# A layer with latent attention, convolution, gated merge and normalised output

A Trainium2 kernel in Tile, and a series of changes to it. Each change is traced through the code, then its result is given.

The kernel computes one layer over S = 256 tokens of width D = 2048: latent attention with H = 16 heads, a three-tap convolution over tokens, two gated square projections, and an output projection with a row norm and a residual. Weights come as units in the order of `plan`: `load_raw` brings a unit into a `raw` tile, `split_unit` cuts it into an F32R part `hi` and a remainder `lo`, and `take` keeps this a few units ahead of use, with three slots each for the tags `raw`, `whi` and `wlo`. `product` forms a product from three TensorE matmuls into a PSUM bank, and ScalarE and VectorE read the banks out. `gate_block` handles three pairs of blocks per gate matrix part with seven products each, using token sums held in `xs`. Matmuls and the other instructions marked with `keep_in_program_order` are kept in program order; elsewhere the tracked reads and writes of each tile give the order, and a slot passes to the next tile of its tag when all accessors of the earlier tile are done.

## The inputs

The reference program's inputs, by name, type and shape:

~~~text
x: float32 [1, 256, 2048]
positions: int32 [1, 256]
pre_norm_g: float32 [2048]
w_in: float32 [2048, 15424]
q_a_norm_g: float32 [512]
w_q_b: float32 [512, 3072]
kv_a_norm_g: float32 [512]
w_kv_b: float32 [512, 4096]
conv_w: float32 [3, 2048]
w_o_mla: float32 [2048, 2048]
w_o_conv: float32 [2048, 2048]
w_out: float32 [2048, 2048]
post_norm_g: float32 [2048]
~~~

## The kernel

This version passes the check below. Parts that the changes do not touch are left out, as marked.

~~~python
import math
from contextlib import ExitStack
import numpy as np
import concourse.bass as bass
import concourse.tile as tile
from concourse import mybir
from concourse._compat import with_exitstack
from concourse.masks import make_causal_mask, make_identity
F32 = mybir.dt.float32
F32R = mybir.dt.float32r
I32 = mybir.dt.int32
AF = mybir.ActivationFunctionType
ALU = mybir.AluOpType
PSUM = bass.MemoryType.PSUM
P = 128
S = 256
NT = S // P
D = 2048
KD = D // P
H = 16
DN = 128
DR = 64
DV = 128
R = 512
KR = R // P
HG = 2
NG = H // HG
HV = 4
NV = H // HV
EPS = 1e-6
SCALE = 1.0 / math.sqrt(DN + DR)
MASKED = -3e38
UNIT = 2048
LINE = 32
HALF = UNIT // 2
SQ = S // 4
XW = S + R
PAIRS = 3
STEP = 4
PV = {}
# ... lines 41 to 47 left out
PV_N = _at
def _two_pi():
    from fractions import Fraction
    return Fraction("6.28318530717958647692528676655900576839433879875021164195")
# ... lines 52 to 62 left out
FINE = _parts_exact(9, 7)
COARSE = _parts_exact(16, 3)
_terms = [(2.0**29 * c, 0, c) for c in FINE] + [(2.0**14 * c, 1, c) for c in FINE]
TERMS = [(w, c) for m, w, c in sorted(_terms, reverse=True) if m > 2.0**-29]
@with_exitstack
def tile_layer(ctx: ExitStack, tc: tile.TileContext, xw, x, pos, pvec, post_g, wc, wz, wcv, wkr, wqk, wqr, wv, cwr, wsq, wg, out):
    nc = tc.nc
    def matmul(*a, **kw):
        return tc.keep_in_program_order(nc.tensor.matmul(*a, **kw))
    def transpose(*a):
        return tc.keep_in_program_order(nc.tensor.transpose(*a))
    const = ctx.enter_context(tc.tile_pool(name="const", bufs=1))
    top = ctx.enter_context(tc.tile_pool(name="top", bufs=1, side="right"))
    ssq = top.tile([P, NT, LINE // 2], F32, name="ssq")
    part = top.tile([P, LINE], F32, name="part")[:, :NT]
    row_s = [top.tile([P, LINE], F32, name=f"fss{t}")[:, :1] for t in range(NT)]
    row_r = [top.tile([P, LINE], F32, name=f"frr{t}")[:, :1] for t in range(NT)]
    top.tile([P, 184], F32, name="top_pad")
    wpool = ctx.enter_context(tc.tile_pool(name="wpool", bufs=1))
    psum = ctx.enter_context(tc.tile_pool(name="psum", bufs=1, space=PSUM))
    dram = ctx.enter_context(tc.tile_pool(name="dram", bufs=1, space=bass.MemoryType.DRAM))
    plan = []
    def add(ap, width=UNIT, kind="half"):
        plan.append((ap, width, kind))
        return len(plan) - 1
    u_qa = [add(xw[i], 2 * XW) for i in range(KD // 2)]
    u_ckv = [add(wc[k]) for k in range(4)]
# ... lines 90 to 92 left out
    for h in range(H):
        g, second = divmod(h, HG)
        if g + 1 < NG:
            made[h].append(("a" if second else "r", g + 1))
    first = [("a", 0), ("r", 0), ("v", 0)]
    order = []
    for h in range(H):
        if h % HV == 0:
            order += [("z", 4 * (h // HV) + i) for i in range(2)]
            order += [("v", h // HV)] if h else []
            order += [("z", 4 * (h // HV) + i) for i in range(2, 4)]
        order += (first if h == 0 else []) + [(h, 0), (h, 1), (h, 2)] + made[h] + [(h, 3)]
    for i, j in order:
        if i == "z":
            u_gate[j // 4][j % 4] = add(wz[j // 4, j % 4])
        elif i in ("a", "r", "v"):
            u_grp[i, j] = add({"a": wqk, "r": wqr, "v": wv}[i][j], R if i == "r" else UNIT)
        else:
            u_head[i][j] = add(wcv[i, j])
    kinds = gate_kinds()
    u_g = [[add(wg[n, b, i], kind=kinds[n, b][i][0]) for i in range(KD // 2)] for n in range(2) for b in range(2)]
    u_d = [[[add(wsq[n, c, k], kind="whole") for k in range(4)] for c in range(4)] for n in range(2)]
    out_order = [(c, k) for c in range(2) for k in range(3)] + [(0, 3), (1, 3)]
    out_order += [(c, k) for c in (2, 3) for k in range(4)]
    u_out = {ck: add(wsq[2, ck[0], ck[1]], kind="whole") for ck in out_order}
    by_dma = {u_d[n][c][k] for n in range(2) for c in range(4) for k in (1, 3)}
    raws, splits, early = {}, {}, {}
    done = {"raw": 0, "split": 0}
    def load_raw(i):
        ap, w, _ = plan[i]
        t = early.get(i)
        if t is None:
            t = wpool.tile([P, UNIT], F32, name=f"raw{i}", tag="raw", bufs=3)
        cuts = {0: (S, XW, 2 * XW), 1: (0, XW, 2 * XW), 2: (0, XW, 2 * XW)}.get(i, (0, w))
        for a, b in zip(cuts[:-1], cuts[1:]):
            nc.sync.dma_start(out=t[:, a:b], in_=ap[:, a:b])
        raws[i] = t
        if i == u_ckv[1]:
            tc.keep_in_program_order(nc.sync.dma_start(out=x_tok, in_=x))
    def slot(i, both=True):
        hi = wpool.tile([P, UNIT], F32R, name=f"whi{i}", tag="whi", bufs=3)
        return hi, wpool.tile([P, UNIT], F32R, name=f"wlo{i}", tag="wlo", bufs=3) if both else None
    def split_unit(i):
        t, (_, w, kind) = raws.pop(i), plan[i]
        if i == u_kr:
            t = t[:, :w].rearrange("p (k c) -> p k c", k=KD)
            both, parts = slot(i, False)[0], []
            for h in range(2):
                part = both[:, h * HALF : (h + 1) * HALF].rearrange("p (k j c) -> p k j c", k=KD // 2, j=2)
                split_act(part[:, :, 0], part[:, :, 1], t[:, h * KD // 2 : (h + 1) * KD // 2])
                parts.append(part.rearrange("p k j c -> p k (j c)"))
            splits[i] = parts
            return
        if i <= u_qa[-1]:
            hi, lo = slot(i)
            for j in range(2):
                k, o = 2 * i + j, j * XW
                src = x_first if k == 0 else t[:, o : o + S]
                split_scaled(x_both, src, k)
                split_act(hi[:, j * R : (j + 1) * R], lo[:, j * R : (j + 1) * R], t[:, o + S : o + XW], True)
            splits[i] = hi, lo
            return
        if u_out[3, 0] <= i < u_out[3, 3]:
            hi, lo = (op.tile([P, UNIT], F32R, name=f"w{o}{i}") for o in ("hi", "lo"))
        else:
            hi, lo = slot(i)
        if kind == "pair":
            splits[i] = split_pair(i, t, hi, lo)
            return
        if i in by_dma:
            nc.scalar.activation(hi[:, :], t[:, :], AF.Copy)
            nc.scalar.activation(lo[:, :], t[:, :], AF.Copy, scale=-1.0)
            nc.gpsimd.dma_start(out=lo[:, :], in_=plan[i][0].bitcast(F32R), accum_op=ALU.add)
            splits[i] = hi, lo
            return
        n = HALF if kind == "half" else UNIT
        for h in range(0, w, n):
            e = min(h + n, w)
            split_act(hi[:, h:e], lo[:, h:e], t[:, h:e])
        splits[i] = hi, lo
    def split_pair(i, t, hi, lo):
        raw = t[:, :].rearrange("p (b c) -> p b c", b=4)
        tf = d1.tile([P, 3, 512], F32, name=f"tf{i}", tag="tf", bufs=1)
        thi, tlo = (d1.tile([P, 3, 512], F32R, name=f"t{o}{i}", tag=f"t{o}", bufs=1) for o in ("hi", "lo"))
        tt = nc.vector.tensor_tensor
        tt(tf[:, :2], raw[:, 1:3], raw[:, 0:1].to_broadcast([P, 2, 512]), op=ALU.subtract)
        tt(raw[:, 0], raw[:, 2], tf[:, 0], op=ALU.add)
        tt(tf[:, 2], raw[:, 3], raw[:, 0], op=ALU.subtract)
        split_act(hi[:, :], lo[:, :], t[:, :])
        split_act(thi[:, :, :], tlo[:, :, :], tf[:, :, :])
        w = {}
        for n, b in ((6, 0), (1, 1), (3, 2), (2, 3)):
            w[n] = [a[:, b * 512 : (b + 1) * 512] for a in (hi, lo)]
        for n, b in ((5, 0), (7, 1), (4, 2)):
            w[n] = [a[:, b] for a in (thi, tlo)]
        return w
    def ahead(i, raw=3, split=1):
        while done["raw"] < min(i + raw, len(plan)):
            load_raw(done["raw"])
            done["raw"] += 1
        while done["split"] < min(i + 1 + split, len(plan)):
            while done["raw"] <= done["split"]:
                load_raw(done["raw"])
                done["raw"] += 1
            split_unit(done["split"])
            done["split"] += 1
    def take(i):
        far_ahead = u_d[0][0][0] <= i < u_out[3, 0]
        ahead(i, raw=3 + far_ahead, split=1 + far_ahead)
        parts = splits.pop(i)
        if isinstance(parts, dict):
            return parts
        def piece(j, n):
            return tuple(a[:, j * n : (j + 1) * n] for a in parts)
        return piece
    def bank(name, tag="mm", bufs=4):
        return psum.tile([P, 512], F32, name=name, tag=tag, bufs=bufs)
    def product(ps, a, b, first, last):
        (ah, al), (bh, bl) = a, b
        matmul(ps, ah, bh, start=first, stop=False)
        matmul(ps, ah, bl, start=False, stop=False)
        matmul(ps, al, bh, start=False, stop=last)
    def halves(blocks):
        for ps, w, both, first, _ in blocks:
            matmul(ps[:, :], w[0], both, start=first, stop=False)
        for ps, w, both, _, last in blocks:
            matmul(ps[:, :S], w[1], both[:, :S], start=False, stop=last)
    def split_act(hi, lo, src, keep=False):
        a = nc.scalar.activation(hi, src, AF.Copy)
        b = nc.vector.tensor_tensor(lo, src, hi.bitcast(F32), op=ALU.subtract)
        if keep:
            tc.keep_in_program_order(a)
            tc.keep_in_program_order(b)
    pv = const.tile([P, -(-PV_N // LINE) * LINE + S], F32, name="pv")
    nc.scalar.dma_start(out=pv[:, :], in_=pvec)
    x_first = pv[:, -(-PV_N // LINE) * LINE :]
    def col(name, k=0):
        o, _ = PV[name]
        return pv[:, o + k : o + k + 1]
    ident = const.tile([P, P], F32, name="ident")
    make_identity(nc, ident[:, :])
    ones = const.tile([P, P], F32, name="ones")
    nc.gpsimd.memset(ones[:, :], 1.0)
    mhalf = const.tile([P, 1], F32, name="mhalf")
    nc.gpsimd.memset(mhalf[:, :], -0.5)
    hpi = const.tile([P, 1], F32, name="hpi")
    nc.gpsimd.memset(hpi[:, :], math.pi / 2)
    warm = const.tile([P, 1], F32, name="warm")
    nc.scalar.activation(warm[:, :], mhalf[:, :], AF.Sigmoid)
    idle = bank("idle", tag="st", bufs=1)
    for _ in range(9):
        matmul(idle[:, :P], ones[:, :], ones[:, :], start=True, stop=True)
    const.tile([P, LINE - 8 + 112], F32, name="const_pad")
    cos_t = const.tile([P, S], F32, name="cos_t")
    sin_t = const.tile([P, S], F32, name="sin_t")
    r_x = const.tile([P, S], F32, name="r_x")
    r_both = const.tile([P, LINE], F32, name="r_both")
    r_col, r_sq = r_both[:, :NT], r_both[:, NT : 2 * NT]
    main = ctx.enter_context(ExitStack())
    hp = ctx.enter_context(tc.tile_pool(name="hp", bufs=1))
    x_both = hp.tile([P, KD, 2 * S], F32R, name="x_both")
    fstack = main.enter_context(ExitStack())
    fp = fstack.enter_context(tc.tile_pool(name="fp", bufs=1, side="right"))
    at_f = fp.tile([P, H, S], F32, name="at_f")
    cv_f = fp.tile([P, KD, S], F32, name="cv_f")
    bstack = main.enter_context(ExitStack())
    bp = bstack.enter_context(tc.tile_pool(name="bp", bufs=1, side="right"))
    qa = bp.tile([P, KR, 2 * S], F32R, name="qa")
    ckv = bp.tile([P, KR, 2 * S], F32R, name="ckv")
    kr = bp.tile([P, 2, S], F32R, name="kr")
    mask = bp.tile([P, 3 * P], F32, name="mask")
    nc.gpsimd.memset(mask[:, :], 0.0)
    for o in (0, 2 * P):
        make_causal_mask(nc, mask[:, o : o + P], mask_val=MASKED)
    lat_f = {n: at_f[:, 4 * i : 4 * i + 4, :].rearrange("p (t k) s -> p t (k s)", t=NT) for i, n in enumerate(("qa", "ckv"))}
    kr_f, kr_g = at_f[:, 8, :], at_f[:, 9, :]
    x_tok = cv_f[:, :, :].rearrange("p (t k) s -> p t (k s)", t=NT)
    n = 2 * XW // S
    for i, area in enumerate((cv_f[:, :n, :], cv_f[:, n : 2 * n, :], at_f[:, H - n :, :])):
        early[u_qa[3 + i]] = area.rearrange("p k s -> p (k s)")
    def temp(name, shape=(P, S), dt=F32, bufs=2, tag=None):
        tag, n = tag or name.rstrip("0123456789_"), shape[-1]
        if n % LINE == 0:
            return bp.tile(list(shape), dt, name=name, tag=tag, bufs=bufs)
        return bp.tile([P, -(-n // LINE) * LINE], dt, name=name, tag=tag, bufs=bufs)[:, :n]
    def turned(src, via, n):
        via = via[:, : P * n]
        v = via.rearrange("p (q k x) -> p q k x", q=4, k=n)
        nc.vector.transpose(v.rearrange("p q k x -> p k q x"), src)
        far = dram.tile([P, P * n], F32, name="far", tag=f"far{n}", bufs=4)
        def go():
            f = far[:, :].rearrange("(q y) (i m) -> i y q m", q=4, i=4)
            for i in range(4):
                m = via[32 * i : 32 * i + 32, :].rearrange("y (q m) -> y q m", q=4)
                tc.keep_in_program_order(nc.gpsimd.dma_start(out=f[i], in_=m))
        def come(dst):
            tc.keep_in_program_order(nc.gpsimd.dma_start(out=dst, in_=far[:, :]))
        return go, come
    def by_rows(t, n):
        return t.rearrange("p (i k x) -> p k i x", i=4, k=n)
    def quarters(t):
        return t.rearrange("p k (i x) -> p k i x", i=4)
    def split_scaled(dst, src, k):
        if k == 0:
            a = nc.vector.tensor_scalar(dst[:, k, :S], src, col("pre_g", k), None, op0=ALU.mult)
        else:
            a = nc.scalar.activation(dst[:, k, :S], src, AF.Copy, scale=col("pre_g", k))
        tc.keep_in_program_order(a)
        tc.keep_in_program_order(
            nc.vector.scalar_tensor_tensor(
                dst[:, k, S:], src, col("pre_g", k), dst[:, k, :S].bitcast(F32), op0=ALU.mult, op1=ALU.subtract
            )
        )
    def squares(name, chunks):
        ss = temp(f"ss_{name}", (P, NT), tag="rms_s")
        for t, (src, junk) in enumerate(chunks):
            a = nc.scalar.activation(junk, src, AF.Square, accum_out=ss[:, t : t + 1])
            if name == "x":
                tc.keep_in_program_order(a)
        return ss
    def inverse_root(r, v):
        tc.keep_in_program_order(
            nc.gpsimd.tensor_tensor(r, v, mhalf[:, :].to_broadcast([P, NT]), op=ALU.pow)
        )
# ... lines 317 to 328 left out
    def input_rows(dgs):
        rb = bank("rb", tag="st", bufs=1)
        for t in range(NT):
            matmul(rb[:, t * P : (t + 1) * P], ones[:, :], dgs[t][:, :], start=True, stop=True)
        nc.scalar.activation(r_x[:, :], rb[:, :S], AF.Copy)
    def whole(dst, ps):
        t = temp("half")
        nc.scalar.activation(t[:, :], ps[:, S:], AF.Copy)
        nc.vector.tensor_tensor(dst, ps[:, :S], t[:, :], op=ALU.add)
    def rows(dst):
        nc.vector.tensor_tensor(dst, dst, r_x[:, :], op=ALU.mult)
    def tables():
# ... lines 341 to 345 left out
        y, n1, n2, r = (temp(f"ta_{n}", (P, SQ), bufs=1) for n in "ymnr")
        def scale(*a, **kw):
            tc.keep_in_program_order(nc.gpsimd.tensor_scalar(*a, **kw))
        def minus(*a):
            tc.keep_in_program_order(nc.gpsimd.tensor_tensor(*a, op=ALU.subtract))
        tc.keep_in_program_order(nc.gpsimd.tensor_copy(y[:, :], pi[:, :]))
        scale(r[:, :], y[:, :], col("freq"), None, op0=ALU.mult)
        def less(r, n, c):
            scale(y[:, :], n[:, :], c, None, op0=ALU.mult)
            minus(r[:, :], r[:, :], y[:, :])
# ... lines 356 to 384 left out
    def rope(src, dst):
        a, b = temp("rp_a", bufs=1), temp("rp_b", bufs=1)
        nc.vector.tensor_tensor(a[:, :], src, cos_t[:, :], op=ALU.mult)
        for q in range(4):
            i, o = slice(32 * q, 32 * q + 32), slice(32 * (q ^ 1), 32 * (q ^ 1) + 32)
            nc.vector.tensor_tensor(b[o, :], src[i, :], sin_t[i, :], op=ALU.mult)
        nc.vector.tensor_tensor(dst, a[:, :], b[:, :], op=ALU.add)
    def latent_products(pss, k, w, wk):
        cols = [x_both[:, k, o : o + P] for o in (0, P, S, S + P)]
        wh, wl_ = w(wk, R)
        for i, ws, first, last in ((0, wh, True, False), (2, wh, False, False), (0, wl_, False, True)):
            for t in range(NT):
                matmul(
                    pss[t][:, :], cols[i + t], ws, start=first and k == 0, stop=last and k == KD - 1
                )
    def latent_norm(name, pss):
        f = lat_f[name]
        ss = squares(name, [(pss[t][:, :], f[:, t, :]) for t in range(NT)])
        v, r = temp(f"v_{name}", (P, NT), tag="rms_v"), temp(f"r_{name}", (P, NT), tag="rms_r")
        nc.vector.scalar_tensor_tensor(v[:, :], ss[:, :], 1.0 / R, r_sq[:, :], op0=ALU.mult, op1=ALU.mult)
        nc.vector.tensor_scalar(v[:, :], v[:, :], EPS, None, op0=ALU.add)
        inverse_root(r[:, :], v[:, :])
        nc.vector.tensor_tensor(r[:, :], r[:, :], r_col[:, :], op=ALU.mult)
        for t in range(NT):
            nc.scalar.activation(f[:, t, :], pss[t][:, :], AF.Copy, scale=r[:, t : t + 1])
    def latent_turn(name, both, g, tags):
        f = lat_f[name]
        for j2 in range(2):
# ... lines 413 to 453 left out
    def key_rope():
        rows(kr_f)
        rope(kr_f, kr_f)
        split_act(kr[:, 0, :], kr[:, 1, :], kr_f)
    def pair(name, shape, bufs=1):
        return [temp(f"{name}_{n}", shape, F32R, bufs, tag=f"{name}_{n}") for n in ("hi", "lo")]
    groups = {}
    def narrow(names, w, j, src):
        pss = [bank(n) for n in names]
        halves([
            (ps, w((j + i) * KR + k, P), src[:, k, :], k == 0, k == KR - 1)
            for i, ps in enumerate(pss) for k in range(KR)
        ])
        for ps in pss:
            f = temp("f")
            whole(f[:, :], ps)
            yield f
    def group_a(g):
        qn, kn = pair("qn", (P, HG, S)), temp("kn", (P, 2, HG, S), F32R, 1)
        w = take(u_grp["a", g])
        for n, src, hi, lo in (("qn", qa, qn[0], qn[1]), ("kn", ckv, kn[:, 0], kn[:, 1])):
            for j, f in enumerate(narrow([f"{n}{g}_{j}" for j in range(HG)], w, HG * (n == "kn"), src)):
                split_act(hi[:, j, :], lo[:, j, :], f[:, :])
        groups["a", g] = qn, kn
    def group_r(g):
        qr = temp("qr", (P, HG, S), F32R)
        (f,) = narrow([f"qr{g}"], take(u_grp["r", g]), 0, qa)
        rope(f[:, :], f[:, :])
        for j in range(HG):
            own, other = (slice(DR * i, DR * i + DR) for i in (j, 1 - j))
            split_act(qr[own, j, :], qr[other, j, :], f[own, :])
        groups["r", g] = qr
# ... lines 486 to 495 left out
    def make(i, j):
        {"a": group_a, "r": group_r, "v": group_v}[i](j)
    def scores(h):
        (qn, kn), qr = groups["a", h // HG], groups["r", h // HG]
        j = h % HG
        sc = bank(f"sc{h}", tag="st", bufs=1)
        t0, t1 = slice(0, P), slice(P, S)
        mm = matmul
        o = sc[:, :S].rearrange("p (i k) -> p i k", i=2)
        mm(o, qn[0][:, j, t0], kn[:, :, j, :P], start=True, stop=False)
        mm(sc[:, :P], qn[1][:, j, t0], kn[:, 0, j, :P], start=False, stop=False)
        mm(o, qr[:, j, t0], kr[:, :, :P], start=False, stop=True)
        o = sc[:, S:]
        product(o, [a[:, j, t1] for a in qn], [kn[:, i, j, :] for i in range(2)], True, False)
        for i in range(2):
            mm(o, qr[:, j, t1], kr[:, i, :], start=False, stop=i == 1)
        if h == 0:
            temp("pad", (P, 4 * LINE), bufs=1)
        p = temp("p", (P, 3 * P), bufs=2)
        half = temp("sc_half", (P, P), bufs=1)
        nc.scalar.activation(half[:, :], sc[:, P:S], AF.Copy)
        nc.vector.tensor_tensor(p[:, :P], sc[:, :P], half[:, :], op=ALU.add)
        nc.vector.tensor_tensor(p[:, :P], p[:, :P], mask[:, :P], op=ALU.add)
        nc.vector.tensor_tensor(p[:, P:], sc[:, S:], mask[:, P:], op=ALU.add)
        mx, sm, rs = temp("mx", (P, NT)), temp("sm", (P, NT)), temp("rs", (P, NT))
        nb = temp("nb", (P, NT))
        for t in range(NT):
            o = slice(t * P, (2 * t + 1) * P)
            nc.vector.reduce_max(mx[:, t : t + 1], p[:, o], axis=mybir.AxisListType.X)
        nc.vector.tensor_scalar(nb[:, :], mx[:, :], -SCALE, None, op0=ALU.mult)
        for t in range(NT):
            o = slice(t * P, (2 * t + 1) * P)
            nc.scalar.activation(
                p[:, o], p[:, o], AF.Exp, bias=nb[:, t : t + 1], scale=SCALE,
                accum_out=sm[:, t : t + 1],
            )
        nc.vector.reciprocal(rs[:, :], sm[:, :])
        for t in range(NT):
            o = slice(t * P, (2 * t + 1) * P)
            nc.vector.tensor_scalar(p[:, o], p[:, o], rs[:, t : t + 1], None, op0=ALU.mult)
        go, come = turned(p[:, :], temp("via", (P, 3 * P), bufs=1), 3)
        go()
        return p, lambda: come(p[:, :])
    def turn(p):
        pt = temp("pt", (P, 2, 3 * P), F32R, 1)
        hi, lo = (pt[:, j : j + 1, :].rearrange("p o (k q) -> p (o k) q", k=3) for j in range(2))
        split_act(quarters(hi), quarters(lo), by_rows(p[:, :], 3), True)
        return pt
    def values(h, pt):
        vv = groups["v", h // HV]
        j = h % HV
        o = bank(f"o{h}", tag="o", bufs=1)
        vs = slice(j * DV, (j + 1) * DV)
        both = o[:, :].rearrange("p (i q) -> p i q", i=2)
        mm = matmul
        mm(both, vv[0][:, 0, vs], pt[:, :, :S], start=True, stop=False)
        mm(o[:, :S], vv[1][:, 0, vs], pt[:, 0, :S], start=False, stop=False)
        mm(o[:, P:S], vv[1][:, 1, vs], pt[:, 0, S:], start=False, stop=False)
        mm(both[:, :, P:], vv[0][:, 1, vs], pt[:, :, S:], start=False, stop=True)
        at = at_t[:, h // HV, :, :].rearrange("p t (i k x) -> p t i k x", i=4, k=HV)[:, :, :, j, :]
        f = temp("f")
        whole(f[:, :], o)
        nc.vector.tensor_tensor(at, f[:, :].rearrange("p (t i x) -> p t i x", t=NT, i=4), at, op=ALU.mult)
    at_t = at_f[:, :, :].rearrange("p (v t k) s -> p v t (k s)", v=NV, t=NT)
    z_ps = {}
    def quarter(pss, w, i, between=None):
        for t in range(NT):
            if t and between:
                between()
            for k4 in range(4):
                k = 4 * i + k4
                a = [x_both[:, k, o + t * P : o + (t + 1) * P] for o in (0, S)]
                product(pss[t][:, :], a, w(k4, 512), k == 0, k == KD - 1)
    def gates(v, i, between=None):
        if i == 0:
            z_ps["now"] = [bank(f"z{v}_{t}") for t in range(NT)]
        quarter(z_ps["now"], take(u_gate[v][i]), i, between)
    def gates_done(v):
        for t in range(NT):
            ps, g, r = z_ps["now"][t], at_t[:, v, t, :], r_col[:, t : t + 1]
            nc.scalar.activation(g, ps[:, :], AF.Sigmoid, scale=r)
            nc.vector.scalar_tensor_tensor(g, ps[:, :], r, g, op0=ALU.mult, op1=ALU.mult)
    def gates_turn(v, t):
        g = at_t[:, v, t, :]
        go, come = turned(g, temp("cw", (P, 512), bufs=2), 4)
        go()
        return lambda: come(g)
    cv_t = cv_f[:, :, :].rearrange("p (j t k) s -> p j t (k s)", j=4, t=NT)
    cv_ps = {}
    def channels(h, i):
        if i == 0:
            cv_ps["now"] = [bank(f"cv{h}_{t}", tag="cv", bufs=2) for t in range(NT)]
        quarter(cv_ps["now"], take(u_head[h][i]), i)
        if i == 3:
            channels_done(*divmod(h, 4))
# ... lines 591 to 601 left out
    def channels_join(j, t):
        u, w = cv_t[:, j, t, :], cv_w[:, t, :]
        nc.vector.tensor_tensor(u, u, w, op=ALU.mult)
        via = temp("cw", (P, 512), bufs=2) if t else temp("mv2", (P, 512), bufs=1, tag="mv2x")
        go, come = turned(u, via, 4)
        go()
        return lambda: come(u)
    def taps(j, t):
        u, parts = cv_t[:, j, t, :], []
        def bring(dst, src):
            tc.keep_in_program_order(nc.gpsimd.dma_start(out=dst, in_=src))
        for d in (1, 2):
            m = temp(f"mv{d}", (P, 512), bufs=1, tag=f"mv{d}x")
            if t:
                bring(m[:d, :], cv_t[P - d :, j, 0, :])
            else:
                tc.keep_in_program_order(nc.gpsimd.memset(m[:d, :], 0.0))
            bring(m[d:, :], u[: P - d, :])
            parts.append(m[:, :])
        def tap(d):
            cw = temp("cw", (P, 512), bufs=2)
            bring(cw[:, :], cwr[2 - d : 3 - d, 512 * j : 512 * (j + 1)].to_broadcast([P, 512]))
            return cw
        def join(dst, a, b, op):
            tc.keep_in_program_order(nc.vector.tensor_tensor(dst, a, b, op=op))
        cws = [tap(d) for d in (1, 2)]
        yield
        for a, cw in zip(parts, cws):
            join(a, a, cw[:, :], ALU.mult)
        join(parts[0], parts[0], parts[1], ALU.add)
        cw = tap(0)
        yield
        join(u, u, cw[:, :], ALU.mult)
        join(u, u, parts[0], ALU.add)
        yield
    cv_w = bp.tile([P, NT, 512], F32, name="cv_w")
    tap, coming, ps_by_head = None, [], {}
    def arrive():
        coming.pop(0)()
    def score(h):
        ps_by_head[h], come = scores(h)
        coming.append(come)
    for h in range(H):
        v, at = divmod(h, HV)
        if at == 0:
            for i in range(4):
                if v == 0 and i == 1:
                    def turn_keys():
                        latent_turn("ckv", ckv, "kv_g", (("mm", 4), ("mm", 4)))
                        next(table_parts)
                    gates(v, i, turn_keys)
                else:
                    gates(v, i)
                if v == 0 and i == 0:
                    latent_turn("qa", qa, "q_g", (("st", 1), ("o", 1)))
                elif v == 0 and i == 2:
                    key_rope()
                elif v and i == 0:
                    arrive()
                    pt = turn(ps_by_head.pop(h - 1))
                elif v and i == 1:
                    values(h - 1, pt)
                    make("v", v)
                    next(tap)
# ... lines 666 to 676 left out
        if at == 0:
            coming.append(gates_turn(v, 0))
        else:
            pt = turn(ps_by_head.pop(h - 1))
        channels(h, 1)
        if at == 0:
            arrive()
            coming.append(gates_turn(v, 1))
        else:
            values(h - 1, pt)
        if h == H - 2:
            score(h + 1)
        if at == 2 or h == H - 1:
            next(tap)
        if at and h < H - 1:
            arrive()
        channels(h, 2)
        if at == 0:
            arrive()
            if v:
                coming.append(channels_join(v - 1, 0))
        if at == 2 or h == H - 1:
            next(tap)
        for i in made[h]:
            make(*i)
        if h == H - 1:
            pt = turn(ps_by_head.pop(h))
        channels(h, 3)
        if at == 0:
            while coming:
                arrive()
        if h == H - 2:
            arrive()
        if h == H - 1:
            values(h, pt)
        if at == 3:
            coming.append(channels_join(v, 1))
        if at == 1:
            tap = taps(v, 1)
            next(tap)
        elif at == 3 and h + 1 < H or h == H - 2:
            tap = taps(v, 0)
            next(tap)
    coming.append(channels_join(3, 0))
    while coming:
        arrive()
    bstack.close()
    sgp = main.enter_context(tc.tile_pool(name="sgp", bufs=1))
    sg = sgp.tile([P, 2, NT, D], F32, name="sg")
    dstack = main.enter_context(ExitStack())
    d1 = dstack.enter_context(tc.tile_pool(name="d1", bufs=1))
    at_both = m_both = x_both
    def split_turned(src, both, c, t):
        ks, ts = slice(4 * c, 4 * c + 4), slice(t * P, (t + 1) * P)
        lo = slice(t * P + S, (t + 1) * P + S)
        split_act(quarters(both[:, ks, ts]), quarters(both[:, ks, lo]), by_rows(src, 4), True)
    def split_branch(i):
        for t in range(NT):
            split_turned(at_t[:, i, t, :], at_both, i, t)
    def split_channels(i):
        j, t = divmod(i, NT)
        split_turned(cv_t[:, j, t, :], cv_both, j, t)
    xs = d1.tile([P, 4, PAIRS, 2, P], F32R, name="xs")
    def token_sums():
        both = x_both[:, :, :].bitcast(F32).rearrange("p (g k) c -> p g k c", k=STEP)[:, :2, :PAIRS]
        xf = d1.tile([P, 2, PAIRS, S], F32, name="xf", tag="tf", bufs=1)
        s = d1.tile([P, 4, PAIRS, P], F32, name="xsf", tag="thi", bufs=1)
        tt = nc.vector.tensor_tensor
        for g in range(2):
            tt(xf[:, g], both[:, g, :, :S], both[:, g, :, S:], op=ALU.add)
        a = [[xf[:, g, :, t * P : (t + 1) * P] for g in range(2)] for t in range(NT)]
        tt(s[:, 0], a[1][0], a[1][1], op=ALU.add)
        tt(s[:, 1], s[:, 0], a[0][0], op=ALU.subtract)
        tt(s[:, 2], a[0][0], a[1][0], op=ALU.subtract)
        tt(s[:, 3], a[0][1], s[:, 1], op=ALU.subtract)
        for i in range(4):
            split_act(xs[:, i, :, 0], xs[:, i, :, 1], s[:, i])
    def side(n, j):
        i = {5: 0, 6: 1, 7: 2, 3: 3}.get(n)
        if i is not None:
            return [xs[:, i, j, h] for h in range(2)]
        k, t = {1: (j, 0), 2: (j + STEP, 0), 4: (j + STEP, 1)}[n]
        return [x_both[:, k, o + t * P : o + (t + 1) * P] for o in (0, S)]
    def wide(name):
        return d1.tile([P, 512], F32, name=name, tag=name, bufs=1)
    TAGS = {7: ("mm", 4), 5: ("mm", 4), 1: ("mm", 4), 6: ("mm", 4), 4: ("cv", 2), 2: ("cv", 2), 3: ("st", 1), 0: ("o", 1)}
    def gate_block(n, b, last):
        units, kinds = u_g[2 * n + b], gate_kinds()[n, b]
        ps = {m: bank(f"g{n}{b}_{m}", *TAGS[m]) for m in TAGS}
        begun = set()
        ends = {}
        for i, (kind, _) in enumerate(kinds):
            for m in TAGS if kind == "pair" else ():
                ends[m] = i
            for m in (2, 3, 4, 0) if kind == "whole" else ():
                ends[m] = i
        last_pair = max(i for i, (kind, _) in enumerate(kinds) if kind == "pair")
        def add_to(m, a, w, i, end):
            product(ps[m][:, :], a, w, m not in begun, end and ends[m] == i)
            begun.add(m)
        for i, (kind, ks) in enumerate(kinds):
            if last:
                for v in {6: (0, 1), 7: (2,)}.get(i, ()):
                    split_branch(v)
            if n == b == i == 0:
                token_sums()
            w = take(units[i])
            if kind == "pair":
                for m in TAGS:
                    if m:
                        add_to(m, side(m, ks[0]), w[m], i, True)
            else:
                for m, t, half in ((2, 0, 0), (3, 0, 1), (4, 1, 0), (0, 1, 1)):
                    for j, k in enumerate(ks):
                        a = [x_both[:, k, o + t * P : o + (t + 1) * P] for o in (0, S)]
                        add_to(m, a, w(2 * j + half, 512), i, j == len(ks) - 1)
            if i == last_pair:
                p1, p5 = wide("p1"), wide("p5")
                u = d1.tile([P, 3, 512], F32, name="u", tag="u", bufs=1)
                nc.scalar.activation(p1[:, :], ps[1][:, :], AF.Copy)
                nc.scalar.activation(p5[:, :], ps[5][:, :], AF.Copy)
                tt = nc.vector.tensor_tensor
                tt(u[:, 0], ps[6][:, :], p1[:, :], op=ALU.add)
                tt(u[:, 2], ps[7][:, :], u[:, 0], op=ALU.add)
                tt(u[:, :2], u[:, 0::2], p5[:, :].rearrange("p (o c) -> p o c", o=1).to_broadcast([P, 2, 512]), op=ALU.subtract)
        for m, t, half, other in ((2, 0, 0, p1[:, :]), (3, 0, 1, u[:, 0]), (4, 1, 0, u[:, 2]), (0, 1, 1, u[:, 1])):
            o = 1024 * b + 512 * half
            g = sg[:, n, t, o : o + 512]
            tt(g, ps[m][:, :], other, op=ALU.add)
            nc.scalar.activation(g, g, AF.Sigmoid, scale=r_col[:, t : t + 1])
    for n in range(2):
        for b in range(2):
            gate_block(n, b, n == b == 1)
    split_branch(3)
    dstack.close()
    cvp = main.enter_context(tc.tile_pool(name="cvp", bufs=1))
    cv_both = cvp.tile([P, KD, 2 * S], F32R, name="cv_both")
    def tokens(c, n, cols):
        pss = [bank(f"sq{c}_{n}_{t}") for t in range(NT)]
        for kk in range(4):
            w = take(u_d[n][c][kk])
            if n == 0 and c < 2:
                split_channels(4 * c + kk)
            for t in range(NT):
                for k4 in range(4):
                    k = 4 * kk + k4
                    a = [cols[:, k, o + t * P : o + (t + 1) * P] for o in (0, S)]
                    product(pss[t][:, :], a, w(k4, 512), k == 0, k == KD - 1)
        return pss
    def features(c, m, m_both):
        for t in range(NT):
            split_turned(m[t], m_both, c, t)
    def merged(n, c):
        return [sg[:, n, t, 512 * c : 512 * c + 512] for t in range(NT)]
    for c in range(4):
        pss = tokens(c, 0, at_both)
        if c == 1:
            fstack.close()
        for t, m in enumerate(merged(0, c)):
            nc.vector.tensor_tensor(m, pss[t][:, :], m, op=ALU.mult)
    waiting = None
    for c in range(4):
        pss = tokens(c, 1, cv_both)
        if waiting is not None:
            features(c - 1, waiting, m_both)
        m, ys, steps = merged(0, c), merged(1, c), []
        for t, y in enumerate(ys):
            nc.vector.tensor_tensor(y, pss[t][:, :], y, op=ALU.mult)
            nc.vector.tensor_tensor(m[t], m[t], y, op=ALU.add)
            steps.append(turned(m[t], y, 4))
        for go, _ in steps:
            go()
        for t, (_, come) in enumerate(steps):
            come(m[t])
        waiting = m
    def out_product(ps, t, w, kk):
        ts = slice(t * P, (t + 1) * P)
        for k4 in range(4):
            k = 4 * kk + k4
            product(ps[:, :], (m_both[:, k, ts], m_both[:, k, t * P + S : (t + 1) * P + S]), w(k4, 512), k == 0, k == KD - 1)
    def out_products(pss, w, kk):
        for t in range(NT):
            out_product(pss[t], t, w, kk)
    pss = [[bank(f"out{c}_{t}") for t in range(NT)] for c in range(2)]
    for i, (c, kk) in enumerate(out_order[:3]):
        w = take(u_out[c, kk])
        if i == 2:
            features(3, waiting, m_both)
        out_products(pss[c], w, kk)
    main.close()
    op = ctx.enter_context(tc.tile_pool(name="op", bufs=1))
    xr = op.tile([P, NT, D], F32, name="xr")
    og = op.tile([P, NT, D], F32, name="og")
    gb = op.tile([P, D], F32, name="gb")
    nc.scalar.dma_start(out=gb[:, :], in_=post_g.to_broadcast([P, D]))
    nc.scalar.dma_start(out=xr[:, :, :], in_=x)
    def out_block(c, t, ps):
        cs = slice(512 * c, 512 * c + 512)
        junk = op.tile([P, 512], F32, name=f"junk{c}_{t}", tag="junk", bufs=2)
        nc.scalar.activation(junk[:, :], ps[:, :], AF.Square, accum_out=ssq[:, t, c : c + 1])
        og_now = nc.vector.tensor_tensor(og[:, t, cs], ps[:, :], gb[:, cs], op=ALU.mult)
        if c == 3:
            tc.keep_in_program_order(og_now)
            return row_norm(t)
    last = []
    def row_norm(t):
        ss, rr = row_s[t], row_r[t]
        nc.scalar.activation(ss[:, :], ssq[:, t, 3:4], AF.Sqrt, scale=1.0 / D, bias=part[:, t : t + 1])
        tc.keep_in_program_order(nc.vector.reciprocal(rr[:, :], ss[:, :]))
        return rr
    def finish(t, rr):
        for a, b in ((0, 256), (256, 512), (512, 1024), (1024, 1536), (1536, 2048)):
            cs = slice(a, b)
            nc.vector.scalar_tensor_tensor(
                og[:, t, cs], og[:, t, cs], rr[:, 0:1], xr[:, t, cs], op0=ALU.mult, op1=ALU.add
            )
            nc.sync.dma_start(out=out[t * P : (t + 1) * P, cs], in_=og[:, t, cs])
    for c, kk in out_order[3:6]:
        out_products(pss[c], take(u_out[c, kk]), kk)
    for c in range(3):
        if c == 2:
            pss.append([bank(f"out{c}_{t}") for t in range(NT)])
        for kk in range(4) if c == 2 else (3,):
            out_products(pss[c], take(u_out[c, kk]), kk)
        for t in range(NT):
            out_block(c, t, pss[c][t])
    nc.vector.reduce_sum(part[:, :], ssq[:, :, :3], axis=mybir.AxisListType.X)
    nc.vector.tensor_scalar(part[:, :], part[:, :], 1.0 / D, EPS, op0=ALU.mult, op1=ALU.add)
    pss = [bank(f"out3_{t}") for t in range(NT)]
    for t in range(NT):
        for kk in range(4):
            if t == 0:
                last.append(take(u_out[3, kk]))
            out_product(pss[t], t, last[kk], kk)
        finish(t, out_block(3, t, pss[t]))
def gate_kinds():
    pairs = [("pair", (k, k + STEP)) for k in range(PAIRS)]
    paired = {k for _, ks in pairs for k in ks}
    rest = [k for k in range(KD) if k not in paired]
    plain = [("whole", ks) for ks in zip(rest[::2], rest[1::2])]
    alternate = []
    for i, pair in enumerate(pairs):
        alternate += [pair, plain[i]]
    alternate += plain[PAIRS:]
    late = [plain[-1]] + [u for u in alternate if u != plain[-1]]
    return {(n, b): late if n == b == 0 else alternate for n in range(2) for b in range(2)}
def _cols(w):
    k, n = w.shape
    return np.ascontiguousarray(
        w.reshape(k // P, P, n // P, P).transpose(2, 1, 0, 3)
    ).reshape(n // P, P, k)
def _gate_unit(w, kind, ks):
    a, b = (w[k] for k in ks)
    order = ((a, 1), (a, 0), (b, 1), (b, 0)) if kind == "pair" else ((a, 0), (a, 1), (b, 0), (b, 1))
    return np.concatenate([m[:, half] for m, half in order], axis=1)
def _feat(v):
    return v.reshape(-1, P).T
def kernel(x, positions, pre_norm_g, w_in, q_a_norm_g, w_q_b, kv_a_norm_g, w_kv_b,
# ... lines 935 to 948 left out
    def grouped(w):
        w = _cols(np.ascontiguousarray(w).reshape(R, -1)).reshape(NG, -1, P, R)
        return np.ascontiguousarray(w.transpose(0, 2, 1, 3)).reshape(NG, P, -1)
    wv = np.ascontiguousarray(wkv[:, :, DN:]).reshape(KR, P, NV, HV * DV)
    wv = np.ascontiguousarray(wv.transpose(2, 1, 0, 3)).reshape(NV, P, -1)
    wqk = np.concatenate([grouped(wq[:, :, :DN]), grouped(wkv[:, :, :DN])], axis=2)
    freq = (10000.0 ** (-np.arange(0, DR, 2) / DR)).astype(np.float32)
    pv = np.zeros((P, PV_N), np.float32)
    cols = {
        "pre_g": _feat(arr(pre_norm_g)), "q_g": _feat(arr(q_a_norm_g)), "kv_g": _feat(arr(kv_a_norm_g)),
        "freq": np.tile(freq, 4)[:, None],
# ... lines 960 to 995 left out
    for name, a in arrays.items():
        ins[f"{name}_dram"] = a
        args.append(
            nc.dram_tensor(f"{name}_dram", a.shape, mybir.dt.from_np(a.dtype), kind="ExternalInput").ap()
        )
    args.append(nc.dram_tensor("out_dram", (S, D), F32, kind="ExternalOutput").ap())
# ... lines 1002 to 1006 left out
~~~

## The check

Each version is built for the chip and then run in the instruction-level simulator with its race detector on. The run must end, and the outputs must be finite and agree with the reference within bounds. A version can fail by a data race (a PSUM bank conflict among them), a semaphore race, a deadlock, NaN or inf, wrong values, a read of memory that it has not written, or a refusal by the build. The simulator fills memory that was never written with NaN and refuses most reads of bytes that still belong to an earlier tile. Tile gives a tile its slot at its first write; tiles of one tag take their slots in the order in which the code first writes them, while other ready work may be reordered; a deadlock over slots is found when the kernel is built.

## Change 1, to the kernel above

~~~diff
--- before.py
+++ after.py
@@ -115,7 +115,6 @@
     out_order = [(c, k) for c in range(2) for k in range(3)] + [(0, 3), (1, 3)]
     out_order += [(c, k) for c in (2, 3) for k in range(4)]
     u_out = {ck: add(wsq[2, ck[0], ck[1]], kind="whole") for ck in out_order}
-    by_dma = {u_d[n][c][k] for n in range(2) for c in range(4) for k in (1, 3)}
     raws, splits, early = {}, {}, {}
     done = {"raw": 0, "split": 0}
     def load_raw(i):
@@ -159,12 +158,6 @@
         if kind == "pair":
             splits[i] = split_pair(i, t, hi, lo)
             return
-        if i in by_dma:
-            nc.scalar.activation(hi[:, :], t[:, :], AF.Copy)
-            nc.scalar.activation(lo[:, :], t[:, :], AF.Copy, scale=-1.0)
-            nc.gpsimd.dma_start(out=lo[:, :], in_=plan[i][0].bitcast(F32R), accum_op=ALU.add)
-            splits[i] = hi, lo
-            return
         n = HALF if kind == "half" else UNIT
         for h in range(0, w, n):
             e = min(h + n, w)
@@ -197,8 +190,7 @@
             split_unit(done["split"])
             done["split"] += 1
     def take(i):
-        far_ahead = u_d[0][0][0] <= i < u_out[3, 0]
-        ahead(i, raw=3 + far_ahead, split=1 + far_ahead)
+        ahead(i)
         parts = splits.pop(i)
         if isinstance(parts, dict):
             return parts
~~~

This change drops the `by_dma` route, so every `u_d` unit is split by `split_act` from its raw tile, and `take` always calls `ahead(i)` with the default lookahead. Two things are to be checked: whether each `raw`, `whi` and `wlo` slot can be released before its next tile's first write, and whether `hi` and `lo` of the former `by_dma` units still sum to the loaded weights.

`take(i)` now calls `ahead(i)` with `raw=3` and `split=1`, so it first loads units up to i+2 and then splits up to unit i+1. With `bufs=3`, the `raw` tile of unit i+2 takes the slot of unit i-1, whose split stands in `take(i-2)`; its readers come earlier in the code. The `whi` and `wlo` tiles of unit i+1 take the slots of unit i-2. For a `u_d` unit those are read by 4 x 2 x 3 = 24 matmuls in `tokens`, all written before `take(i-1)`. The units `u_out[3, 0]` to `u_out[3, 2]`, kept for both values of `t`, have tiles of their own in `op`. The slot waits of the loads and splits in `take` all point at earlier work, so they form no circle.

A `u_d` unit has kind "whole", so `n` is UNIT = 2048 and the loop makes one pass over all columns. `split_act` writes `hi` as the rounded copy and `lo` as `src` minus `hi`. The removed route formed the same difference from a negated copy plus the weights. The 16 former units therefore still sum to the loaded values.

Verdict: it passes the check.

Result: the version passed the check.

## Change 2, to the kernel above

~~~diff
--- before.py
+++ after.py
@@ -197,8 +197,7 @@
             split_unit(done["split"])
             done["split"] += 1
     def take(i):
-        far_ahead = u_d[0][0][0] <= i < u_out[3, 0]
-        ahead(i, raw=3 + far_ahead, split=1 + far_ahead)
+        ahead(i)
         parts = splits.pop(i)
         if isinstance(parts, dict):
             return parts
~~~

This change makes `take` call `ahead(i)` with the default lookahead for all units, while the `by_dma` units keep their accumulating DMA. Two things are to be checked: whether each accumulating DMA into `lo` lands after the negated copy and before the matmuls that read it, and whether the three slots each of `raw`, `whi` and `wlo` are released in an order that the shorter lookahead can follow.

For a `by_dma` unit ScalarE writes `hi` and then `lo` with `scale=-1.0`, and `nc.gpsimd.dma_start` adds the weights from HBM into `lo`. The DMA reads and writes the tile that the negated copy wrote, so it is tracked as waiting for that copy; the matmul with `bl` reads the same tile and waits for the DMA. The Trainium skill's page on DMA states that accumulation belongs to the GpSimd queue and that only the full count of 16 means all data has landed. `lo` ends as the weights minus `hi`, and nothing else touches it in between.

`take(i)` loads up to unit i+2 and splits up to i+1. The `raw` tile of unit i+2 takes the slot of unit i-1, split in `take(i-2)`; a `by_dma` unit frees it after its two copies, since the DMA's source is `plan[i][0]`, not `t`. The `whi` and `wlo` tiles of unit i+1 take the slots of unit i-2, whose matmuls, 24 in `tokens` for a `u_d` unit, stand before `take(i-1)`; `u_out[3, 0]` to `u_out[3, 2]`, read for both values of `t`, have tiles of their own in `op`. The slot waits of the loads and splits in `take` all point backwards in the code, so the shorter lookahead closes no circle.

Verdict: it passes the check.

Result: the version passed the check.

## Change 3, on top of change 1

~~~diff
--- before.py
+++ after.py
@@ -691,8 +691,6 @@
             next(tap)
         for i in made[h]:
             make(*i)
-        if h == H - 1:
-            pt = turn(ps_by_head.pop(h))
         channels(h, 3)
         if at == 0:
             while coming:
~~~

This change removes the call of `turn` for head `H - 1` that stood before the last `channels(h, 3)`, leaving the later `values(h, pt)` in place. Two things are to be checked: whether the `pt` that `values` reads for head `H - 1` holds that head's probabilities, and whether the single `pt` slot stays valid until the last matmul that reads it.

For h = H - 1 = 15, `divmod(h, HV)` gives v = 3 and at = 3. Before `channels(h, 1)` the branch for at other than 0 runs `pt = turn(ps_by_head.pop(h - 1))`, which turns the probabilities of head 14, and `values(h - 1, pt)` uses them. After `channels(h, 3)` the line `values(h, pt)` runs for h = 15. No assignment of `pt` now stands between the two, so `pt` is still head 14's tile, while `vs` and `at` select head 15's value columns and gate. Head 15's own entry stays in `ps_by_head` unread.

`turn` makes its tile with tag `pt` and one buffer. No later `pt` tile is written, so head 14's tile keeps the slot through the four matmuls of the last `values`; every element read has been written.

The run therefore ends with finite numbers, but head 15's 128 features are its values weighted by head 14's softmax. `split_branch(3)` puts them into `at_both`, `tokens(c, 0, at_both)` spreads them over all 2048 columns, and the output projection carries the error into the result.

Verdict: it gives wrong values.

Result: the version gave wrong values.

~~~text
output 0 (1, 256, 2048): relative error 3.384e-01 (under 2e-2 is asked for); farthest at (0, 236, 616): -10.07895278930664 for -0.5306355953216553
~~~
